# A change to a kernel

A Trainium2 kernel in raw Bass for eight cores. Each change is traced through the code before it is run; then its result is given, and at the end why.

## The inputs

From the reference program:

~~~python
D_MODEL = 1024
BATCH = 4
SEQ = 4096
DEPTH = 1
N_HEADS_A = 8
HEAD_DIM_A = 64
V_DIM_A = 2 * HEAD_DIM_A
QK_WIDTH_A = N_HEADS_A * 2 * HEAD_DIM_A
WIDTH_A = N_HEADS_A * V_DIM_A
Q_BLOCK = 128
CHUNK = 128
N_GROUPS_B = 8
GROUP_DIM_B = 128
WIDTH_B = N_GROUPS_B * GROUP_DIM_B
SECTION_SIZES = (QK_WIDTH_A, QK_WIDTH_A, WIDTH_A, WIDTH_A, WIDTH_B, WIDTH_B, WIDTH_B, D_MODEL, D_MODEL)
IN_WIDTH = 3 * QK_WIDTH_A + WIDTH_A + 3 * WIDTH_B + 2 * D_MODEL
EPS = 1e-6
SUBLN_EPS = 1e-5
NEG_INF = -1e30
def setup_inputs(seed: int = 0) -> dict:
    key = jax.random.key(seed)
    ks = jax.random.split(key, 20)
    f32 = jnp.float32
    nrm = lambda k, shp, s: jax.random.normal(k, shp, f32) * s
    return {
        "x": jax.random.normal(ks[0], (BATCH, SEQ, D_MODEL), f32),
        "norm_g": 1.0 + nrm(ks[1], (DEPTH, D_MODEL), 0.02),
        "w_in": nrm(ks[2], (DEPTH, D_MODEL, IN_WIDTH), D_MODEL ** -0.5),
        "lam_q1": nrm(ks[3], (DEPTH, HEAD_DIM_A), 0.1),
        "lam_k1": nrm(ks[4], (DEPTH, HEAD_DIM_A), 0.1),
        "lam_q2": nrm(ks[5], (DEPTH, HEAD_DIM_A), 0.1),
        "lam_k2": nrm(ks[6], (DEPTH, HEAD_DIM_A), 0.1),
        "subln_g": 1.0 + nrm(ks[7], (DEPTH, V_DIM_A), 0.02),
        "ln_b_g": 1.0 + nrm(ks[8], (DEPTH, WIDTH_B), 0.02),
        "ln_b_b": nrm(ks[9], (DEPTH, WIDTH_B), 0.02),
        "w_s": nrm(ks[10], (DEPTH, N_GROUPS_B, CHUNK, CHUNK), CHUNK ** -0.5),
        "b_s": 1.0 + nrm(ks[11], (DEPTH, N_GROUPS_B, CHUNK), 0.02),
        "w_a": nrm(ks[12], (DEPTH, WIDTH_A, D_MODEL), WIDTH_A ** -0.5),
        "w_b": nrm(ks[13], (DEPTH, WIDTH_B, D_MODEL), WIDTH_B ** -0.5),
        "w_out": nrm(ks[14], (DEPTH, D_MODEL, D_MODEL), D_MODEL ** -0.5),
        "final_g": 1.0 + nrm(ks[15], (D_MODEL,), 0.02),
    }
~~~

## The kernel

This version passes the check below. Parts that the changes do not touch are left out, as marked.

~~~python
import contextlib
import numpy as np
import ml_dtypes
import concourse.bass as bass
import concourse.mybir as mybir
from concourse.bass_utils import run_bass_kernel_spmd
F32 = mybir.dt.float32
BF16 = mybir.dt.bfloat16
I32 = mybir.dt.int32
AF = mybir.ActivationFunctionType
ALU = mybir.AluOpType
NPBF = ml_dtypes.bfloat16
D = 1024
SEQ = 4096
NB = 32
NOWN = 16
NH = 8
EPS = 1e-6
SUBLN_EPS = 1e-5
LAM_INIT = 0.8 - 0.6 * 1.0
NEG = -30000.0
VW = 130
NX = 10
NP = 4
NWB = 4
WINDOW = [2, 3, 5, 9, 16, 16, 16, 16]
C_Q, C_K, C_V, C_ZA, C_U, C_VB, C_ZB, C_GA, C_GB = [i * 1024 for i in range(9)]
NPROJ = 20
HEADS = [7, 6, 5, 4, 3, 2, 1, 0]
GRAIN = [128, 128, 256, 512, 512, 512, 512, 512]
NDJ = 16
SPAN = {128: 127, 256: 383, 512: 895}
NQUANTA = 8 * NPROJ
def head_steps(h):
    W = WINDOW[h]
    steps = []
    for G in range(4):
        s0 = 4 * G
        for j in range(max(0, s0 - (W - 1)), s0 + 4):
            lo = max(s0, j)
            hi = min(s0 + 3, j + W - 1)
            if hi < lo:
                continue
            for which in range(2):
                steps.append((G, j, which, (lo - s0) * 128, (hi - s0 + 1) * 128, j - s0 if j >= s0 else -1))
    return steps
def bias_column(h, kind, dj):
    return (h * 3 + kind) * NDJ + dj
NBIAS = 3 * NDJ * NH
def segments(h, step):
    G, j, which, c0, c1, i_d = step
    g = GRAIN[h]
    cuts = {c0, c1} | set(range(c0 - c0 % g + g, c1, g))
    if which and i_d >= 0:
        cuts |= {min(c0 + 128, c1)}
    cuts = sorted(cuts)
    out = []
    for a, b in zip(cuts, cuts[1:]):
        block = 4 * G + -(-b // g) * g // 128 - 1
        kind = 2 if which and i_d >= 0 and a < c0 + 128 else which
        out.append((a, b, bias_column(h, kind, block - j)))
    return out
def quanta_of(p):
    steps = head_steps(HEADS[p])
    if p + 1 == NH:
        return [0] * len(steps)
    pe = [0.67 * (s[4] - s[3]) / 512 for s in steps]
    act = [sum(0.18 + 0.00167 * (b - a) for a, b, _ in segments(HEADS[p], s)) for s in steps]
    want = [act[min(n + 1, len(steps) - 1)] - pe[n] for n in range(len(steps))]
    low, high = 0.0, 60.0
    for _ in range(60):
        level = (low + high) / 2
        if sum(max(0.0, (level + x) / 0.216) for x in want) < NQUANTA:
            low = level
        else:
            high = level
    done, owed, out = 0, 0.0, []
    for x in want:
        owed += max(0.0, (high + x) / 0.216)
        n = min(int(owed + 0.5), 8 - done % 8)
        done = min(NQUANTA, done + n)
        owed -= n
        out.append(done)
    out[-1] = NQUANTA
    return out
def tiles():
    return [(half, tg, c4) for half in range(2) for tg in range(4) for c4 in range(4)]
def first_units():
    return [0, 1, 2, 8, 9, 10, 3, 11] + [12, 13, 14, 15] + [u for i in range(4, 8) for u in (i, 12 + i)]
def first_schedule():
    units, done, out = first_units(), 0, []
    for t in range(NB):
        groups = max(0, (t - 2) // 4)
        ready = 0
        while ready < NPROJ and (units[ready] % 4 + 4 * (4 <= units[ready] < 8 or units[ready] >= 16)) < groups:
            ready += 1
        if t >= 8:
            done = min(done + 8, 8 * ready)
        out.append(done)
    return out
def psum_uses():
    order, filled = [0, 1, 2, 3, 7, 4, 5, 6], [0] * 8
    units = [("rw", hf) for hf in range(2)]
    units += [("vb", hf, s) for hf in range(2) for s in range(NOWN)]
    units += [("za",) + x for x in tiles()]
    for n, x in enumerate(tiles()):
        units.append(("u",) + x)
        if n % 2:
            units.append(("ya", n // 2))
    for x in tiles():
        units += [("zb",) + x, ("mix",) + x]
    for br in range(2):
        for x in tiles():
            units += [("y", br) + x, ("g", br) + x]
    units += [("out", hf, s) for s in range(NOWN) for hf in range(2)]
    table = {}
    for k, key in enumerate(units):
        b = order[k % 8]
        table[key] = (b, filled[b])
        filled[b] += 1
    return table
def build_nc():
    nc = bass.Bass("TRN2", target_bir_lowering=False)
    def din(name, shape, dt=F32):
        return nc.dram_tensor(name, list(shape), dt, kind="ExternalInput").ap()
# ... lines 126 to 136 left out
    wst_d = din("w_sT", [8, 128, 128])
# ... lines 138 to 142 left out
    out_d = nc.dram_tensor("out", [NOWN * 128, D], F32, kind="ExternalOutput").ap()
    es = contextlib.ExitStack()
    es1 = contextlib.ExitStack()
    es1a = contextlib.ExitStack()
    es2 = contextlib.ExitStack()
    def sbuf(stack, name, shape, dt):
        return stack.enter_context(nc.sbuf_tensor("sb_" + name, list(shape), dt))
    def semaphore(name):
        return es.enter_context(nc.semaphore(name))
    with es:
        psall = es.enter_context(nc.psum_tensor("psall", [128, 4096], F32))
        def bank(i):
            return psall[:, i * 512:(i + 1) * 512]
        def tbank(i):
            return bank(i).bitcast(BF16)[:, 0:1024].rearrange("p (c t) -> p c t", c=8)
# ... lines 158 to 167 left out
        wsb = sbuf(es, "wsb", [128, 8, 128], BF16)
# ... lines 169 to 174 left out
        ones = sbuf(es, "ones", [128, 128], BF16)
        with es1:
            hT_oth = sbuf(es1, "hT_oth", [128, 8, NOWN * 128], BF16)
            V, KT, QT, wQ, wK, wV = [], [], [], [], [], []
            for b_ in range(2):
                V.append(sbuf(es1, "V%d" % b_, [128, NB, VW], BF16))
                KT.append(sbuf(es1, "KT%d" % b_, [128, SEQ], BF16))
                QT.append(sbuf(es1, "QT%d" % b_, [128, NOWN * 128], BF16))
                wQ.append(sbuf(es1, "wQ%d" % b_, [128, 8, 256], BF16))
                wK.append(sbuf(es1, "wK%d" % b_, [128, 8, 256], BF16))
                wV.append(sbuf(es1, "wV%d" % b_, [128, 8, 256], BF16))
                if b_ == 0:
                    with es1a:
                        xt = [sbuf(es1a, "xt%d" % i, [128, D], F32) for i in range(NX)]
# ... lines 189 to 191 left out
            P = [sbuf(es1, "P%d" % i, [128, 2, 512], BF16) for i in range(NP)]
            fo = [sbuf(es1, "fo%d" % i, [128, 8, VW], F32) for i in range(2)]
            fin = [sbuf(es1, "fin%d" % i, [128, 4, 128], F32) for i in range(2)]
            rl = sbuf(es1, "rl", [128, 12], F32)
            wst = sbuf(es1, "wst", [128, 8, 128], F32)
            tri01 = sbuf(es1, "tri01", [128, 128], F32)
            trim = sbuf(es1, "trim", [128, 128], BF16)
            bias = sbuf(es1, "bias", [128, NBIAS], F32)
            lamv = sbuf(es1, "lamv", [128, 4 * 64], F32)
            junkp = sbuf(es1, "junkp", [128, 64], F32)
        with es2:
            WB = [sbuf(es2, "wh%d" % i, [128, 8, 512], BF16) for i in range(NWB)]
            Z = sbuf(es2, "Z", [128, NOWN, D], BF16)
            YA = sbuf(es2, "YA", [128, 8, NOWN * 128], BF16)
            YB = sbuf(es2, "YB", [128, 8, NOWN * 128], BF16)
            tA = [sbuf(es2, "tA%d" % i, [128, 512], BF16) for i in range(2)]
            tB = [sbuf(es2, "tB%d" % i, [128, 512], BF16) for i in range(2)]
        MT = Z[:].rearrange("p s d -> p (s d)").rearrange("p (c t) -> p c t", c=8)
# ... lines 210 to 212 left out
        s_const = semaphore("s_const")
        s_mask_c = semaphore("s_mask_c")
        s_bias = semaphore("s_bias")
        s_lamv = semaphore("s_lamv")
        s_sgc = semaphore("s_sgc")
        s_gbc = semaphore("s_gbc")
        s_x = [semaphore("s_x%d" % i) for i in range(NX)]
        s_wqkv = [[semaphore("s_w%s%d" % (c, i)) for c in "kqv"] for i in range(2)]
        s_wh = [semaphore("s_wh%d" % i) for i in range(NWB)]
        s_c2 = semaphore("s_c2")
        s_fg = semaphore("s_fg")
        s_xr = [semaphore("s_xr%d" % i) for i in range(NOWN)]
        s_out = semaphore("s_out")
        s_sq = semaphore("s_sq")
        s_ms = semaphore("s_ms")
        s_rt = semaphore("s_rt")
        s_rc = semaphore("s_rc")
        s_xs = semaphore("s_xs")
        s_tp = semaphore("s_tp")
        s_hta = semaphore("s_hta")
        s_htd = semaphore("s_htd")
        s_lamp = semaphore("s_lamp")
        s_lame = semaphore("s_lame")
        s_ssz = semaphore("s_ssz")
        s_vones = semaphore("s_vones")
        s_proj = semaphore("s_proj")
        s_pev = semaphore("s_pev")
        s_pea = semaphore("s_pea")
        s_qk = semaphore("s_qk")
        s_exp = semaphore("s_exp")
        s_pv = semaphore("s_pv")
        s_mask = semaphore("s_mask")
        s_oc = [semaphore("s_oc%d" % i) for i in range(3)]
        s_ch = semaphore("s_ch")
        s_rs = semaphore("s_rs")
        s_full = [semaphore("s_full%d" % i) for i in range(8)]
        s_empty = [semaphore("s_empty%d" % i) for i in range(8)]
        s_wsb = semaphore("s_wsb")
        s_vbs = semaphore("s_vbs")
        s_on = semaphore("s_on")
        s_vn = semaphore("s_vn")
        s_unit = semaphore("s_unit")
        s_fsq = semaphore("s_fsq")
        s_fms = semaphore("s_fms")
        s_frt = semaphore("s_frt")
        s_fo2 = semaphore("s_fo2")
        STEPS = [(p, st) for p in range(NH) for st in head_steps(HEADS[p])]
        DONE = [d for p in range(NH) for d in quanta_of(p)]
        FIRST = [sum(1 for p, _ in STEPS if p < q) for q in range(NH + 1)]
        NSTEPS = len(STEPS)
        MASKED = [sum(1 for _, s in STEPS[:n] if s[5] >= 0 and not s[2]) for n in range(NSTEPS + 1)]
        PVS = [sum(1 for _, s in STEPS[:n] if s[5] < 0 or s[2] or s[4] - s[3] > 128) for n in range(NSTEPS + 1)]
        def group_of(n):
            return 4 * STEPS[n][0] + STEPS[n][1][0]
        LAST_IN = {}
        for n, (p, (G, j, which, c0, c1, i_d)) in enumerate(STEPS):
# ... lines 269 to 272 left out
        USE = psum_uses()
        WSRC = [(w_in_d, C_VB), (w_in_d, C_VB + 512), (w_in_d, C_ZA), (w_in_d, C_ZA + 512),
# ... lines 275 to 278 left out
        LAST_OF = [("vb", hf, NOWN - 1) for hf in range(2)]
        LAST_OF += [(job, half, 3, 3) for job in ("za", "u", "zb") for half in range(2)]
        LAST_OF += [("g", br, half, 3, 3) for br in range(2) for half in range(2)]
        JOB_OF = [0, 1, 2, 3, 4, 5, 6, 7, 8, 8, 9, 9, 10, 10, 11, 11, 12, 12]
        def hT_blk(bi):
            return (hT_own, bi) if bi < NOWN else (hT_oth, bi - NOWN)
        def oreg(i, m):
            r = 2 * i + m
            return psall[:, (4 + r // 3) * 512 + (r % 3) * VW:(4 + r // 3) * 512 + (r % 3 + 1) * VW], r // 3
        FIRST_UNITS = first_units()
        def evicted(p, u):
            return NPROJ // 2 + NPROJ * (p - 1) + u + 1
        def full(eng, key):
            b, used = USE[key]
            eng.wait_ge(s_full[b], used + 1)
        def emptied(eng, key):
            b, used = USE[key]
            eng.wait_ge(s_empty[b], used + 1)
        def gate_read(eng, a):
            if a < 32:
                eng.wait_ge(s_unit, a + 1)
            else:
                br, n = divmod(a - 32, 32)
                emptied(eng, ("y", br) + tiles()[n])
        def ht_done(eng, t):
            if t % 2 == 0:
                eng.wait_ge(s_hta, t // 2 + 1)
            else:
                eng.wait_ge(s_htd, t // 2 + 1)
        def sp_program():
            e = nc.sync
            for t in range(NB):
# ... lines 311 to 313 left out
                if t == NX:
                    e.dma_start(out=sgc[:], in_=sgc_d[:, :]).then_inc(s_sgc, 16)
                    e.dma_start(out=lamv[:], in_=lam_d[:].partition_broadcast(128)).then_inc(s_lamv, 16)
                    e.dma_start(out=trim[:], in_=tri_d[:, :]).then_inc(s_mask_c, 16)
                    e.dma_start(out=bias[:], in_=bias_d[:, :]).then_inc(s_bias, 16)
                if t >= NX:
                    e.wait_ge(s_xs, t - NX + 1)
                e.dma_start(out=xt[t % NX][:], in_=x_d[t * 128:(t + 1) * 128, :]).then_inc(s_x[t % NX], 16)
            e.dma_start(out=wst[:], in_=wst_d.rearrange("g s t -> s g t")).then_inc(s_c2, 16)
            e.dma_start(out=tri01[:], in_=tri01_d[:, :]).then_inc(s_c2, 16)
            e.dma_start(out=c3[:].rearrange("p g t -> p (g t)"), in_=bs_d[:].partition_broadcast(128)).then_inc(s_c2, 16)
            e.dma_start(out=lng[:], in_=lng_d[:, :]).then_inc(s_c2, 16)
            e.dma_start(out=lnb[:], in_=lnb_d[:, :]).then_inc(s_c2, 16)
            full(e, ("ya", NOWN - 1))
            for s in range(8):
# ... lines 329 to 339 left out
            e.wait_ge(s_out, 16 * 2 * NOWN)
        def pool_program():
            e = nc.gpsimd
            def v_ones(b_):
                e.memset(V[b_][:, :, 128:129], 1.0).then_inc(s_vones, 1)
                e.memset(V[b_][:, :, 129:130], 0.0).then_inc(s_vones, 1)
            def pair_weights(pp):
                hp = HEADS[2 * pp] // 2
                for wt, c0, s_w in ((wK, C_K, 0), (wQ, C_Q, 1), (wV, C_V, 2)):
                    e.dma_start(out=wt[pp % 2][:], in_=w_in_d[:, c0 + hp * 256:c0 + (hp + 1) * 256].rearrange(
                        "(dc p) c -> p dc c", p=128)).then_inc(s_wqkv[pp % 2][s_w], 16)
            def gate_weights(n, ch):
                src, c0 = WSRC[n]
                e.dma_start(out=WB[n % NWB][:, :, ch * 256:(ch + 1) * 256],
                            in_=src[:, c0 + ch * 256:c0 + (ch + 1) * 256].rearrange(
                                "(dc p) c -> p dc c", p=128)).then_inc(s_wh[n % NWB], 16)
            v_ones(0)
            e.wait_ge(s_x[0], 16)
            pair_weights(0)
            e.wait_ge(s_hta, NOWN)
            e.wait_ge(s_htd, NOWN)
            v_ones(1)
            pair_weights(1)
            e.wait_ge(s_mask_c, 16)
            step_weights = 0
            for n, (p, (G, j, which, c0, c1, i_d)) in enumerate(STEPS):
                if n == FIRST[p] and p in (2, 4):
                    e.wait_ge(s_proj, NPROJ * p)
                    pair_weights(p // 2 + 1)
                if p == NH - 1 and step_weights < 8:
                    if step_weights == 0:
                        e.wait_ge(s_proj, NPROJ * NH)
                    gate_weights(step_weights // 2, step_weights % 2)
                    step_weights += 1
                if i_d >= 0 and not which:
                    e.wait_ge(s_exp, n + 1)
                    blk = P[n % NP][:, :, c0:c0 + 128]
                    e.tensor_tensor(out=blk, in0=blk, in1=trim[:, :].unsqueeze(1).to_broadcast([128, 2, 128]),
                                    op=ALU.mult).then_inc(s_mask, 1)
            for n in range(NWB, len(WSRC)):
                full(e, LAST_OF[JOB_OF[n - NWB]])
                for ch in range(2):
                    gate_weights(n, ch)
        def pe_program():
            e = nc.tensor
            def transposes(t):
                e.wait_ge(s_xs, t + 1)
                if t >= 4:
                    ht_done(e, t - 4)
                for dc in range(8):
                    mm = e.transpose(tbank(t % 4)[:, dc, :], xs[t % 2][:, dc * 128:(dc + 1) * 128], ident[:])
                mm.then_inc(s_tp, 1)
            def quantum(p, k):
                u, q = divmod(k, 8)
                b = 7
                if p == 0:
                    i = u
                    u = FIRST_UNITS[i]
                    b = 4 + i % 4
                    if q == 0 and i >= 4:
                        e.wait_ge(s_pea if i % 2 else s_pev, (i - 4) // 2 + 1)
                    if q == 0:
                        for t in range(4 * (u % 4), 4 * (u % 4) + 4):
                            ht_done(e, t + NOWN * (4 <= u < 8 or u >= 16))
                elif q == 0:
                    e.wait_ge(s_pev, evicted(p, u) - 1)
                w0 = HEADS[p] % 2 * 128
                wi = p // 2 % 2
                if q == 0 and p % 2 == 0 and u in (0, 8, 12):
                    e.wait_ge(s_wqkv[wi][{0: 0, 8: 1, 12: 2}[u]], 16 * (p // 4 + 1))
                if u < 12:
                    wt = wK[wi] if u < 8 else wQ[wi]
                    tg = u if u < 8 else u - 8
                    ht = hT_own if tg < 4 else hT_oth
                    lo = (tg % 4) * 512
                    mm = e.matmul(bank(b), lhsT=wt[:, q, w0:w0 + 128], rhs=ht[:, q, lo:lo + 512],
                                  start=(q == 0), stop=(q == 7))
                else:
                    b4 = q // 2
                    ht, lb = hT_blk((u - 12) * 4 + b4)
                    for dc in range(4 * (q % 2), 4 * (q % 2) + 4):
                        mm = e.matmul(bank(b)[:, b4 * 128:(b4 + 1) * 128], lhsT=ht[:, dc, lb * 128:(lb + 1) * 128],
                                      rhs=wV[wi][:, dc, w0:w0 + 128], start=(dc == 0), stop=(dc == 7))
                if q == 7:
                    mm.then_inc(s_proj, 1)
            def qk(n):
                p, (G, j, which, c0, c1, i_d) = STEPS[n]
                bi = NOWN * which + j
                if n == 0:
                    e.wait_ge(s_pev, NPROJ // 2)
                    e.wait_ge(s_pea, NPROJ // 2)
                elif n == FIRST[p]:
                    e.wait_ge(s_pev, evicted(p, 11))
                if n >= 2:
                    e.wait_ge(s_exp, n - 1)
                for m in range(2):
                    S = bank(2 * (n % 2) + m)
                    mm = e.matmul(S[:, c0:c1], lhsT=KT[p % 2][64 * m:64 * m + 64, bi * 128:(bi + 1) * 128],
                                  rhs=QT[p % 2][64 * m:64 * m + 64, G * 512 + c0:G * 512 + c1], start=True, stop=True)
                mm.then_inc(s_qk, 1)
            begun = set()
            def pv_block(n, i):
                p, (G, j, which, c0, c1, i_d) = STEPS[n]
                g = 4 * p + G
                for m in range(2):
                    reg, ob = oreg(i, m)
                    first = (g, ob) not in begun
                    begun.add((g, ob))
                    if g and first:
                        e.wait_ge(s_oc[ob], g)
                    mm = e.matmul(reg, lhsT=P[n % NP][:, m, i * 128:(i + 1) * 128], rhs=V[p % 2][:, NOWN * which + j, :],
                                  start=first, stop=False, skip_group_check=True)
                return mm
            def pv(n):
                p, (G, j, which, c0, c1, i_d) = STEPS[n]
                if n == 0:
                    e.wait_ge(s_vones, 2)
                elif n == FIRST[p]:
                    e.wait_ge(s_vones, 4)
                    e.wait_ge(s_pev, evicted(p, 19))
                if which and i_d >= 0:
                    e.wait_ge(s_mask, MASKED[n])
                    mm = pv_block(n - 1, i_d)
                if PVS[n + 1] > PVS[n]:
                    e.wait_ge(s_exp, n + 1)
                for i in range(c0 // 128, c1 // 128):
                    if which or i != i_d:
                        mm = pv_block(n, i)
                if PVS[n + 1] > PVS[n]:
                    mm.then_inc(s_pv, 1)
            e.wait_ge(s_const, 16)
            sched = first_schedule()
            for t in range(NB):
                transposes(t)
                for k in range(sched[t - 1] if t else 0, sched[t]):
                    quantum(0, k)
            for k in range(sched[-1], NQUANTA):
                quantum(0, k)
            qk(0)
            for n in range(NSTEPS):
# ... lines 480 to 488 left out
                if not late:
                    pv(n)
            def ready(key):
                b, used = USE[key]
                if used:
                    e.wait_ge(s_empty[b], used)
                elif 4 <= b < 7:
                    e.wait_ge(s_oc[b - 4], 4 * NH)
                return b
            def channel_major(key, wt, srcT, c4, tg):
                b = ready(key)
                for dc in range(8):
                    mm = e.matmul(bank(b), lhsT=wt[:, dc, c4 * 128:(c4 + 1) * 128],
                                  rhs=srcT[:, dc, tg * 512:(tg + 1) * 512], start=(dc == 0), stop=(dc == 7))
                mm.then_inc(s_full[b], 1)
            e.wait_ge(s_exp, NSTEPS)
            e.wait_ge(s_pev, evicted(NH - 1, NPROJ - 1))
            e.wait_ge(s_wsb, 1)
            for hf in range(2):
                b = ready(("rw", hf))
                e.matmul(bank(b), lhsT=ones[:], rhs=wsb[:, 4 * hf:4 * hf + 4, :], start=True, stop=True
                         ).then_inc(s_full[b], 1)
            for hf in range(2):
                e.wait_ge(s_wh[hf], 32)
                for s in range(NOWN):
                    b = ready(("vb", hf, s))
                    for dc in range(8):
                        mm = e.matmul(bank(b), lhsT=hT_own[:, dc, s * 128:(s + 1) * 128], rhs=WB[hf][:, dc, :],
                                      start=(dc == 0), stop=(dc == 7))
                    mm.then_inc(s_full[b], 1)
            for half, tg, c4 in tiles():
                if tg == 0 and c4 == 0:
                    e.wait_ge(s_wh[2 + half], 32)
                channel_major(("za", half, tg, c4), WB[2 + half], hT_own, c4, tg)
            for n, (half, tg, c4) in enumerate(tiles()):
# ... lines 524 to 526 left out
                if n % 2:
# ... lines 528 to 530 left out
                    for cc in range(8):
                        mm = e.transpose(tbank(b)[:, cc, :], o_n[:, s, cc * 128:(cc + 1) * 128], ident[:])
                    mm.then_inc(s_full[b], 1)
            for half, tg, c4 in tiles():
                if tg == 0 and c4 == 0:
# ... lines 536 to 540 left out
                for i in range(4):
                    mm = e.matmul(bank(b)[:, i * 128:(i + 1) * 128], lhsT=Z[:, 4 * tg + i, g * 128:(g + 1) * 128],
                                  rhs=wsb[:, g, :], start=True, stop=True)
                mm.then_inc(s_full[b], 1)
            for br in range(2):
                srcT = YB if br else YA
# ... lines 547 to 561 left out
            for s in range(NOWN):
                e.wait_ge(s_unit, 32 + 16 + 4 * (s // 4) + 4)
                for hf in range(2):
                    b = ready(("out", hf, s))
                    for ec in range(8):
                        mm = e.matmul(bank(b), lhsT=MT[:, ec, s * 128:(s + 1) * 128], rhs=WB[hf][:, ec, :],
                                      start=(ec == 0), stop=(ec == 7))
                    mm.then_inc(s_full[b], 1)
        def act_program():
            e = nc.scalar
            def square(t):
                c4 = 4 * t
                e.wait_ge(s_x[t % NX], 16 * (t // NX + 1))
                if t:
                    e.wait_ge(s_sq, t)
                e.activation(out=junk[:], in_=xt[t % NX][:], func=AF.Square,
                             accum_out=st0[:, c4:c4 + 1]).then_inc(s_sq, 1)
            def root(t):
                c4 = 4 * t
                e.wait_ge(s_ms, t + 1)
                e.activation(out=st0[:, c4 + 2:c4 + 3], in_=st0[:, c4 + 1:c4 + 2], func=AF.Sqrt).then_inc(s_rt, 1)
            def evict(t):
                e.wait_ge(s_tp, t + 1)
                ht, lb = hT_blk(t)
                e.activation(out=ht[:, :, lb * 128:(lb + 1) * 128], in_=tbank(t % 4),
                             func=AF.Copy).then_inc(s_hta, 1)
            def proj_evict(i):
                u = FIRST_UNITS[i]
                e.wait_ge(s_proj, i + 1)
                if u < 12:
                    dst = KT if u < 8 else QT
                    lo = u * 512 if u < 8 else (u - 8) * 512
                    ins = e.activation(out=dst[0][:, lo:lo + 512], in_=bank(4 + i % 4), func=AF.Copy)
                else:
                    vg = u - 12
                    ins = e.activation(out=V[0][:, vg * 4:(vg + 1) * 4, 0:128],
                                       in_=bank(4 + i % 4).rearrange("p (b e) -> p b e", b=4), func=AF.Copy)
                ins.then_inc(s_pea, 1)
            sched = first_schedule()
            done = 0
            for i in range(NB + 4):
                if i < NB:
                    square(i)
                if 0 <= i - 1 < NB:
                    root(i - 1)
                if 0 <= i - 3 < NB and (i - 3) % 2 == 0:
                    evict(i - 3)
                units = sched[i - 4] // 8 if i >= 4 else 0
                for k in range(done, units):
                    if k % 2:
                        proj_evict(k)
                done = units
            for k in range(done, NPROJ):
                if k % 2:
                    proj_evict(k)
            e.wait_ge(s_htd, NOWN)
            e.wait_ge(s_lamp, 2)
            e.activation(out=lamw[:, 2:4], in_=lamw[:, 0:2], func=AF.Exp).then_inc(s_lame, 1)
            e.wait_ge(s_bias, 16)
            for n, (p, step) in enumerate(STEPS):
                e.wait_ge(s_qk, n + 1)
                if n >= NP:
                    e.wait_ge(s_pv, PVS[n - NP + 2])
                S = psall[:, (n % 2) * 1024:(n % 2 + 1) * 1024].rearrange("p (m n) -> p m n", m=2)
                for a, b, col in segments(HEADS[p], step):
# ... lines 627 to 637 left out
            for job, dst, func in (("za", YA, AF.Silu), ("u", YB, AF.Gelu_apprx_tanh)):
                for half, tg, c4 in tiles():
                    b, used = USE[(job, half, tg, c4)]
                    e.wait_ge(s_full[b], used + 1)
                    e.activation(out=dst[:, half * 4 + c4, tg * 512:(tg + 1) * 512], in_=bank(b),
                                 func=func).then_inc(s_empty[b], 1)
            a = 0
            for key, func in [(("zb",) + x, AF.Silu) for x in tiles()] + [
# ... lines 646 to 648 left out
                if a >= 2:
                    gate_read(e, a - 2)
                e.activation(out=tA[a % 2][:], in_=bank(b), func=func).then_inc(s_empty[b], 1)
                a += 1
            def final_root(s):
                e.wait_ge(s_fms, s + 1)
                e.activation(out=fst[:, 5 * s + 3:5 * s + 4], in_=fst[:, 5 * s + 2:5 * s + 3], func=AF.Sqrt,
                             scale=1.0 / D, bias=epsc[:, 0:1]).then_inc(s_frt, 1)
            for s in range(NOWN):
                for hf in range(2):
# ... lines 659 to 666 left out
        def dve_program():
            e = nc.vector
            steps = [0]
            def then_next(ins):
                steps[0] += 1
                ins.then_inc(s_ch, 1)
                e.wait_ge(s_ch, steps[0])
            def rsqrt_magic(xin, yout, tmp):
                then_next(e.tensor_scalar(out=yout.bitcast(I32), in0=xin.bitcast(I32), scalar1=1, scalar2=None,
                                          op0=ALU.arith_shift_right))
                then_next(e.tensor_scalar(out=yout.bitcast(I32), in0=yout.bitcast(I32), scalar1=-1,
                                          scalar2=0x5f3759df, op0=ALU.mult, op1=ALU.add))
                for _ in range(3):
                    then_next(e.tensor_tensor(out=tmp, in0=yout, in1=yout, op=ALU.mult))
                    then_next(e.tensor_tensor(out=tmp, in0=tmp, in1=xin, op=ALU.mult))
                    then_next(e.tensor_scalar(out=tmp, in0=tmp, scalar1=-0.5, scalar2=1.5, op0=ALU.mult, op1=ALU.add))
                    then_next(e.tensor_tensor(out=yout, in0=yout, in1=tmp, op=ALU.mult))
# ... lines 684 to 689 left out
            def mean_square(t):
                c4 = 4 * t
                e.wait_ge(s_sq, t + 1)
                e.tensor_scalar(out=st0[:, c4 + 1:c4 + 2], in0=st0[:, c4:c4 + 1], scalar1=1.0 / D, scalar2=EPS,
                                op0=ALU.mult, op1=ALU.add).then_inc(s_ms, 1)
            def normalize(t):
                c4 = 4 * t
                e.wait_ge(s_rt, t + 1)
                e.reciprocal(out=st0[:, c4 + 3:c4 + 4], in_=st0[:, c4 + 2:c4 + 3]).then_inc(s_rc, 1)
                e.wait_ge(s_rc, t + 1)
                if t >= 2:
                    e.wait_ge(s_tp, t - 1)
                e.scalar_tensor_tensor(out=xs[t % 2][:], in0=xt[t % NX][:], scalar=st0[:, c4 + 3:c4 + 4], in1=gbc[:],
                                       op0=ALU.mult, op1=ALU.mult).then_inc(s_xs, 1)
            def evict(t):
                e.wait_ge(s_tp, t + 1)
                ht, lb = hT_blk(t)
                e.tensor_copy(out=ht[:, :, lb * 128:(lb + 1) * 128], in_=tbank(t % 4)).then_inc(s_htd, 1)
            def proj_evict(p, u):
                b = 7
                e.wait_ge(s_proj, NPROJ * p + u + 1)
                if p == 0:
                    b = 4 + u % 4
                    u = FIRST_UNITS[u]
                if u < 12:
                    dst = KT if u < 8 else QT
                    lo = u * 512 if u < 8 else (u - 8) * 512
                    e.tensor_copy(out=dst[p % 2][:, lo:lo + 512], in_=bank(b)).then_inc(s_pev, 1)
                else:
                    vg = u - 12
                    e.tensor_copy(out=V[p % 2][:, vg * 4:(vg + 1) * 4, 0:128],
                                  in_=bank(b).rearrange("p (b e) -> p b e", b=4)).then_inc(s_pev, 1)
            def out_copy(g, ob, n):
                e.wait_ge(s_pv, PVS[n + 1])
                k = 2 if ob == 2 else 3
                e.tensor_copy(out=fo[g % 2][:, 3 * ob:3 * ob + k, :].rearrange("p r e -> p (r e)"),
                              in_=psall[:, (4 + ob) * 512:(4 + ob) * 512 + k * VW]).then_inc(s_oc[ob], 1)
            NPIECES = 7
            def finalize(g, k):
# ... lines 729 to 754 left out
            for i in range(NB + 4):
# ... lines 756 to 761 left out
                if i == 24:
# ... lines 763 to 766 left out
                    e.scalar_tensor_tensor(out=junkp[:, 0:64], in0=lamv[:, 128:192], scalar=1.0, in1=lamv[:, 192:256],
                                           op0=ALU.mult, op1=ALU.mult, accum_out=lamw[:, 1:2]).then_inc(s_lamp, 1)
                units = sched[i - 4] // 8 if i >= 4 else 0
                for k in range(done, units):
                    if k % 2 == 0:
                        proj_evict(0, k)
                done = units
            for k in range(done, NPROJ):
                if k % 2 == 0:
                    proj_evict(0, k)
            e.wait_ge(s_hta, NOWN)
# ... lines 778 to 780 left out
            e.wait_ge(s_sgc, 16)
            then_next(e.tensor_scalar(out=sgc[:], in0=sgc[:], scalar1=1.0 - LAM_INIT, scalar2=None, op0=ALU.mult))
            e.wait_ge(s_c2, 80)
            e.tensor_tensor(out=wsb[:], in0=wst[:], in1=tri01[:, :].unsqueeze(1).to_broadcast([128, 8, 128]),
                            op=ALU.mult).then_inc(s_wsb, 1)
            piece = NPIECES
            for n in range(NSTEPS):
# ... lines 788 to 813 left out
            for hf in range(2):
                b, used = USE[("rw", hf)]
                e.wait_ge(s_full[b], used + 1)
                for g in range(4 * hf, 4 * hf + 4):
                    ins = e.scalar_tensor_tensor(out=c3[:, g, :], in0=bank(b)[:, g % 4 * 128:(g % 4 + 1) * 128],
                                                 scalar=lnb[:, g:g + 1], in1=c3[:, g, :], op0=ALU.mult, op1=ALU.add)
                ins.then_inc(s_empty[b], 1)
            for hf in range(2):
                for s in range(NOWN):
# ... lines 823 to 868 left out
            for br in range(2):
                for half, tg, c4 in tiles():
# ... lines 871 to 874 left out
                    if br == 0:
                        e.tensor_tensor(out=m_t, in0=tA[a % 2][:], in1=bank(by), op=ALU.mult).then_inc(s_empty[by], 1)
                    else:
                        n = a - 64
# ... lines 879 to 886 left out
            def final_scale(s):
                e.wait_ge(s_frt, s + 1)
                then_next(e.reciprocal(out=fst[:, 5 * s + 4:5 * s + 5], in_=fst[:, 5 * s + 3:5 * s + 4]))
                for hf in range(2):
                    xh = xr[s][:, hf * 512:(hf + 1) * 512]
                    e.scalar_tensor_tensor(out=xh, in0=xh, scalar=fst[:, 5 * s + 4:5 * s + 5],
                                           in1=fgb[:, hf * 512:(hf + 1) * 512], op0=ALU.mult,
                                           op1=ALU.mult).then_inc(s_fo2, 1)
            e.wait_ge(s_fg, 16)
            for s in range(NOWN + 2):
# ... lines 897 to 900 left out
                if s < NOWN:
                    e.wait_ge(s_xr[s], 16)
                    for hf in range(2):
                        b, used = USE[("out", hf, s)]
                        e.wait_ge(s_full[b], used + 1)
                        xh = xr[s][:, hf * 512:(hf + 1) * 512]
                        e.tensor_tensor(out=xh, in0=xh, in1=bank(b), op=ALU.add).then_inc(s_empty[b], 1)
                if s == NOWN:
                    final_scale(s - 2)
# ... lines 910 to 918 left out
def _core_order(p):
    own = [2 * s + p for s in range(NOWN)]
    oth = [2 * s + 1 - p for s in range(NOWN)]
    return own, oth
# ... lines 923 to 936 left out
    wst = np.ascontiguousarray(np.asarray(w_s, f32)[0].transpose(0, 2, 1))
# ... lines 938 to 940 left out
    tri01 = (ki[:, None] <= ki[None, :]).astype(f32)
# ... lines 942 to 948 left out
        bias = np.zeros((128, NBIAS), f32)
# ... lines 950 to 962 left out
def assemble(results):
    out = np.zeros((4, SEQ, D), np.float32)
    for c in range(8):
        b, p = c // 2, c % 2
        own, _ = _core_order(p)
        r = np.asarray(results[c]["out"]).reshape(NOWN, 128, D)
        ov = out[b].reshape(NB, 128, D)
        for s, blk in enumerate(own):
            ov[blk] = r[s]
    return out
def kernel(**inputs):
    nc = build_nc()
    in_maps = make_in_maps(**inputs)
    res = run_bass_kernel_spmd(nc, in_maps, core_ids=list(range(8)))
    return assemble(res.results)
~~~

## The check

Each version is built for the chip and then run in the instruction-level simulator with its race detector on. The run must end, and the outputs must be finite and agree with the reference within bounds. A version can fail by a data race, a semaphore race, a deadlock, NaN or inf, wrong values, a read of memory that it has not written, or a refusal by the build. The simulator fills memory that was never written with NaN and refuses most reads of bytes that still belong to an earlier tile.

## Change 1, to the kernel above

~~~diff
--- before.py
+++ after.py
@@ -25,12 +25,12 @@
 NWB = 4
 WINDOW = [2, 3, 5, 9, 16, 16, 16, 16]
 C_Q, C_K, C_V, C_ZA, C_U, C_VB, C_ZB, C_GA, C_GB = [i * 1024 for i in range(9)]
-NPROJ = 20
+NPROJ = [28, 12, 28, 12, 28, 12, 28, 12]
+PROJ0 = [sum(NPROJ[:p]) for p in range(9)]
 HEADS = [7, 6, 5, 4, 3, 2, 1, 0]
 GRAIN = [128, 128, 256, 512, 512, 512, 512, 512]
 NDJ = 16
 SPAN = {128: 127, 256: 383, 512: 895}
-NQUANTA = 8 * NPROJ
 def head_steps(h):
     W = WINDOW[h]
     steps = []
@@ -64,13 +64,14 @@
     steps = head_steps(HEADS[p])
     if p + 1 == NH:
         return [0] * len(steps)
+    total = 8 * NPROJ[p + 1]
     pe = [0.67 * (s[4] - s[3]) / 512 for s in steps]
     act = [sum(0.18 + 0.00167 * (b - a) for a, b, _ in segments(HEADS[p], s)) for s in steps]
     want = [act[min(n + 1, len(steps) - 1)] - pe[n] for n in range(len(steps))]
     low, high = 0.0, 60.0
     for _ in range(60):
         level = (low + high) / 2
-        if sum(max(0.0, (level + x) / 0.216) for x in want) < NQUANTA:
+        if sum(max(0.0, (level + x) / 0.216) for x in want) < total:
             low = level
         else:
             high = level
@@ -78,26 +79,33 @@
     for x in want:
         owed += max(0.0, (high + x) / 0.216)
         n = min(int(owed + 0.5), 8 - done % 8)
-        done = min(NQUANTA, done + n)
+        done = min(total, done + n)
         owed -= n
         out.append(done)
-    out[-1] = NQUANTA
+    out[-1] = total
     return out
 def tiles():
     return [(half, tg, c4) for half in range(2) for tg in range(4) for c4 in range(4)]
 def first_units():
-    return [0, 1, 2, 8, 9, 10, 3, 11] + [12, 13, 14, 15] + [u for i in range(4, 8) for u in (i, 12 + i)]
+    return [0, 1, 2, 8, 9, 10, 3, 11] + list(range(12, 20)) + [u for i in range(4, 8) for u in (i, 12 + 2 * i, 13 + 2 * i)]
+def unit_blocks(u):
+    if u < 12:
+        return range(4 * (u % 8), 4 * (u % 8) + 4)
+    return range(2 * (u - 12), 2 * (u - 12) + 2)
 def first_schedule():
     units, done, out = first_units(), 0, []
     for t in range(NB):
-        groups = max(0, (t - 2) // 4)
         ready = 0
-        while ready < NPROJ and (units[ready] % 4 + 4 * (4 <= units[ready] < 8 or units[ready] >= 16)) < groups:
+        while ready < NPROJ[0] and unit_blocks(units[ready])[-1] + 3 <= t:
             ready += 1
-        if t >= 8:
-            done = min(done + 8, 8 * ready)
+        if t >= 7:
+            done = min(done + 9, 8 * ready)
         out.append(done)
     return out
+def v_slots(pp):
+    return pp % 2, (1 if pp == 0 else 2)
+def v_slot(p):
+    return v_slots(p // 2)[1 - p % 2]
 def psum_uses():
     order, filled = [0, 1, 2, 3, 7, 4, 5, 6], [0] * 8
     units = [("rw", hf) for hf in range(2)]
@@ -175,9 +183,14 @@
         ones = sbuf(es, "ones", [128, 128], BF16)
         with es1:
             hT_oth = sbuf(es1, "hT_oth", [128, 8, NOWN * 128], BF16)
-            V, KT, QT, wQ, wK, wV = [], [], [], [], [], []
+            V3 = sbuf(es1, "V", [128, 3, NB, VW], BF16)
+            tri01 = sbuf(es1, "tri01", [128, 128], F32)
+            trim = sbuf(es1, "trim", [128, 128], BF16)
+            bias = sbuf(es1, "bias", [128, NBIAS], F32)
+            lamv = sbuf(es1, "lamv", [128, 4 * 64], F32)
+            junkp = sbuf(es1, "junkp", [128, 64], F32)
+            KT, QT, wQ, wK, wV = [], [], [], [], []
             for b_ in range(2):
-                V.append(sbuf(es1, "V%d" % b_, [128, NB, VW], BF16))
                 KT.append(sbuf(es1, "KT%d" % b_, [128, SEQ], BF16))
                 QT.append(sbuf(es1, "QT%d" % b_, [128, NOWN * 128], BF16))
                 wQ.append(sbuf(es1, "wQ%d" % b_, [128, 8, 256], BF16))
@@ -193,12 +206,7 @@
             fo = [sbuf(es1, "fo%d" % i, [128, 8, VW], F32) for i in range(2)]
             fin = [sbuf(es1, "fin%d" % i, [128, 4, 128], F32) for i in range(2)]
             rl = sbuf(es1, "rl", [128, 12], F32)
-            wst = sbuf(es1, "wst", [128, 8, 128], F32)
-            tri01 = sbuf(es1, "tri01", [128, 128], F32)
-            trim = sbuf(es1, "trim", [128, 128], BF16)
-            bias = sbuf(es1, "bias", [128, NBIAS], F32)
-            lamv = sbuf(es1, "lamv", [128, 4 * 64], F32)
-            junkp = sbuf(es1, "junkp", [128, 64], F32)
+            wst = fo[1][:].rearrange("p r e -> p (r e)")[:, 0:1024].rearrange("p (g t) -> p g t", g=8)
         with es2:
             WB = [sbuf(es2, "wh%d" % i, [128, 8, 512], BF16) for i in range(NWB)]
             Z = sbuf(es2, "Z", [128, NOWN, D], BF16)
@@ -287,7 +295,11 @@
             return psall[:, (4 + r // 3) * 512 + (r % 3) * VW:(4 + r // 3) * 512 + (r % 3 + 1) * VW], r // 3
         FIRST_UNITS = first_units()
         def evicted(p, u):
-            return NPROJ // 2 + NPROJ * (p - 1) + u + 1
+            return PROJ0[p] - NPROJ[0] // 2 + u + 1
+        def v_out(p, u):
+            lo, hi = v_slots(p // 2)
+            t = unit_blocks(u)[0]
+            return V3[:, lo:hi + 1:hi - lo, t:t + 2, 0:128]
         def full(eng, key):
             b, used = USE[key]
             eng.wait_ge(s_full[b], used + 1)
@@ -319,7 +331,9 @@
                 if t >= NX:
                     e.wait_ge(s_xs, t - NX + 1)
                 e.dma_start(out=xt[t % NX][:], in_=x_d[t * 128:(t + 1) * 128, :]).then_inc(s_x[t % NX], 16)
-            e.dma_start(out=wst[:], in_=wst_d.rearrange("g s t -> s g t")).then_inc(s_c2, 16)
+            e.wait_ge(s_xs, NB)
+            e.wait_ge(s_tp, NB)
+            e.dma_start(out=wst, in_=wst_d.rearrange("g s t -> s g t")).then_inc(s_c2, 16)
             e.dma_start(out=tri01[:], in_=tri01_d[:, :]).then_inc(s_c2, 16)
             e.dma_start(out=c3[:].rearrange("p g t -> p (g t)"), in_=bs_d[:].partition_broadcast(128)).then_inc(s_c2, 16)
             e.dma_start(out=lng[:], in_=lng_d[:, :]).then_inc(s_c2, 16)
@@ -340,9 +354,10 @@
             e.wait_ge(s_out, 16 * 2 * NOWN)
         def pool_program():
             e = nc.gpsimd
-            def v_ones(b_):
-                e.memset(V[b_][:, :, 128:129], 1.0).then_inc(s_vones, 1)
-                e.memset(V[b_][:, :, 129:130], 0.0).then_inc(s_vones, 1)
+            def v_ones():
+                for i in range(3):
+                    e.memset(V3[:, i, :, 128:129], 1.0).then_inc(s_vones, 1)
+                    e.memset(V3[:, i, :, 129:130], 0.0).then_inc(s_vones, 1)
             def pair_weights(pp):
                 hp = HEADS[2 * pp] // 2
                 for wt, c0, s_w in ((wK, C_K, 0), (wQ, C_Q, 1), (wV, C_V, 2)):
@@ -353,22 +368,21 @@
                 e.dma_start(out=WB[n % NWB][:, :, ch * 256:(ch + 1) * 256],
                             in_=src[:, c0 + ch * 256:c0 + (ch + 1) * 256].rearrange(
                                 "(dc p) c -> p dc c", p=128)).then_inc(s_wh[n % NWB], 16)
-            v_ones(0)
+            v_ones()
             e.wait_ge(s_x[0], 16)
             pair_weights(0)
             e.wait_ge(s_hta, NOWN)
             e.wait_ge(s_htd, NOWN)
-            v_ones(1)
             pair_weights(1)
             e.wait_ge(s_mask_c, 16)
             step_weights = 0
             for n, (p, (G, j, which, c0, c1, i_d)) in enumerate(STEPS):
                 if n == FIRST[p] and p in (2, 4):
-                    e.wait_ge(s_proj, NPROJ * p)
+                    e.wait_ge(s_proj, PROJ0[p])
                     pair_weights(p // 2 + 1)
                 if p == NH - 1 and step_weights < 8:
                     if step_weights == 0:
-                        e.wait_ge(s_proj, NPROJ * NH)
+                        e.wait_ge(s_proj, PROJ0[NH])
                     gate_weights(step_weights // 2, step_weights % 2)
                     step_weights += 1
                 if i_d >= 0 and not which:
@@ -399,8 +413,8 @@
                     if q == 0 and i >= 4:
                         e.wait_ge(s_pea if i % 2 else s_pev, (i - 4) // 2 + 1)
                     if q == 0:
-                        for t in range(4 * (u % 4), 4 * (u % 4) + 4):
-                            ht_done(e, t + NOWN * (4 <= u < 8 or u >= 16))
+                        for t in unit_blocks(u):
+                            ht_done(e, t)
                 elif q == 0:
                     e.wait_ge(s_pev, evicted(p, u) - 1)
                 w0 = HEADS[p] % 2 * 128
@@ -415,19 +429,19 @@
                     mm = e.matmul(bank(b), lhsT=wt[:, q, w0:w0 + 128], rhs=ht[:, q, lo:lo + 512],
                                   start=(q == 0), stop=(q == 7))
                 else:
-                    b4 = q // 2
-                    ht, lb = hT_blk((u - 12) * 4 + b4)
-                    for dc in range(4 * (q % 2), 4 * (q % 2) + 4):
-                        mm = e.matmul(bank(b)[:, b4 * 128:(b4 + 1) * 128], lhsT=ht[:, dc, lb * 128:(lb + 1) * 128],
-                                      rhs=wV[wi][:, dc, w0:w0 + 128], start=(dc == 0), stop=(dc == 7))
+                    b2 = q // 4
+                    ht, lb = hT_blk(unit_blocks(u)[b2])
+                    for dc in range(2 * (q % 4), 2 * (q % 4) + 2):
+                        mm = e.matmul(bank(b)[:, b2 * 256:(b2 + 1) * 256], lhsT=ht[:, dc, lb * 128:(lb + 1) * 128],
+                                      rhs=wV[wi][:, dc, :], start=(dc == 0), stop=(dc == 7))
                 if q == 7:
                     mm.then_inc(s_proj, 1)
             def qk(n):
                 p, (G, j, which, c0, c1, i_d) = STEPS[n]
                 bi = NOWN * which + j
                 if n == 0:
-                    e.wait_ge(s_pev, NPROJ // 2)
-                    e.wait_ge(s_pea, NPROJ // 2)
+                    e.wait_ge(s_pev, NPROJ[0] // 2)
+                    e.wait_ge(s_pea, NPROJ[0] // 2)
                 elif n == FIRST[p]:
                     e.wait_ge(s_pev, evicted(p, 11))
                 if n >= 2:
@@ -447,16 +461,15 @@
                     begun.add((g, ob))
                     if g and first:
                         e.wait_ge(s_oc[ob], g)
-                    mm = e.matmul(reg, lhsT=P[n % NP][:, m, i * 128:(i + 1) * 128], rhs=V[p % 2][:, NOWN * which + j, :],
+                    mm = e.matmul(reg, lhsT=P[n % NP][:, m, i * 128:(i + 1) * 128], rhs=V3[:, v_slot(p), NOWN * which + j, :],
                                   start=first, stop=False, skip_group_check=True)
                 return mm
             def pv(n):
                 p, (G, j, which, c0, c1, i_d) = STEPS[n]
                 if n == 0:
-                    e.wait_ge(s_vones, 2)
-                elif n == FIRST[p]:
-                    e.wait_ge(s_vones, 4)
-                    e.wait_ge(s_pev, evicted(p, 19))
+                    e.wait_ge(s_vones, 6)
+                elif n == FIRST[p] and p % 2 == 0:
+                    e.wait_ge(s_pev, evicted(p, 27))
                 if which and i_d >= 0:
                     e.wait_ge(s_mask, MASKED[n])
                     mm = pv_block(n - 1, i_d)
@@ -473,7 +486,7 @@
                 transposes(t)
                 for k in range(sched[t - 1] if t else 0, sched[t]):
                     quantum(0, k)
-            for k in range(sched[-1], NQUANTA):
+            for k in range(sched[-1], 8 * NPROJ[0]):
                 quantum(0, k)
             qk(0)
             for n in range(NSTEPS):
@@ -502,7 +515,7 @@
                                   rhs=srcT[:, dc, tg * 512:(tg + 1) * 512], start=(dc == 0), stop=(dc == 7))
                 mm.then_inc(s_full[b], 1)
             e.wait_ge(s_exp, NSTEPS)
-            e.wait_ge(s_pev, evicted(NH - 1, NPROJ - 1))
+            e.wait_ge(s_pev, evicted(NH - 1, 11))
             e.wait_ge(s_wsb, 1)
             for hf in range(2):
                 b = ready(("rw", hf))
@@ -593,9 +606,8 @@
                     lo = u * 512 if u < 8 else (u - 8) * 512
                     ins = e.activation(out=dst[0][:, lo:lo + 512], in_=bank(4 + i % 4), func=AF.Copy)
                 else:
-                    vg = u - 12
-                    ins = e.activation(out=V[0][:, vg * 4:(vg + 1) * 4, 0:128],
-                                       in_=bank(4 + i % 4).rearrange("p (b e) -> p b e", b=4), func=AF.Copy)
+                    ins = e.activation(out=v_out(0, u), in_=bank(4 + i % 4).rearrange("p (b h e) -> p h b e", b=2, h=2),
+                                       func=AF.Copy)
                 ins.then_inc(s_pea, 1)
             sched = first_schedule()
             done = 0
@@ -611,7 +623,7 @@
                     if k % 2:
                         proj_evict(k)
                 done = units
-            for k in range(done, NPROJ):
+            for k in range(done, NPROJ[0]):
                 if k % 2:
                     proj_evict(k)
             e.wait_ge(s_htd, NOWN)
@@ -707,7 +719,7 @@
                 e.tensor_copy(out=ht[:, :, lb * 128:(lb + 1) * 128], in_=tbank(t % 4)).then_inc(s_htd, 1)
             def proj_evict(p, u):
                 b = 7
-                e.wait_ge(s_proj, NPROJ * p + u + 1)
+                e.wait_ge(s_proj, PROJ0[p] + u + 1)
                 if p == 0:
                     b = 4 + u % 4
                     u = FIRST_UNITS[u]
@@ -716,9 +728,8 @@
                     lo = u * 512 if u < 8 else (u - 8) * 512
                     e.tensor_copy(out=dst[p % 2][:, lo:lo + 512], in_=bank(b)).then_inc(s_pev, 1)
                 else:
-                    vg = u - 12
-                    e.tensor_copy(out=V[p % 2][:, vg * 4:(vg + 1) * 4, 0:128],
-                                  in_=bank(b).rearrange("p (b e) -> p b e", b=4)).then_inc(s_pev, 1)
+                    e.tensor_copy(out=v_out(p, u), in_=bank(b).rearrange("p (b h e) -> p h b e", b=2, h=2)
+                                  ).then_inc(s_pev, 1)
             def out_copy(g, ob, n):
                 e.wait_ge(s_pv, PVS[n + 1])
                 k = 2 if ob == 2 else 3
@@ -771,7 +782,7 @@
                     if k % 2 == 0:
                         proj_evict(0, k)
                 done = units
-            for k in range(done, NPROJ):
+            for k in range(done, NPROJ[0]):
                 if k % 2 == 0:
                     proj_evict(0, k)
             e.wait_ge(s_hta, NOWN)
@@ -781,7 +792,7 @@
             e.wait_ge(s_sgc, 16)
             then_next(e.tensor_scalar(out=sgc[:], in0=sgc[:], scalar1=1.0 - LAM_INIT, scalar2=None, op0=ALU.mult))
             e.wait_ge(s_c2, 80)
-            e.tensor_tensor(out=wsb[:], in0=wst[:], in1=tri01[:, :].unsqueeze(1).to_broadcast([128, 8, 128]),
+            e.tensor_tensor(out=wsb[:], in0=wst, in1=tri01[:, :].unsqueeze(1).to_broadcast([128, 8, 128]),
                             op=ALU.mult).then_inc(s_wsb, 1)
             piece = NPIECES
             for n in range(NSTEPS):
~~~

### Trace

1. The diff in order.
   - Constants: `NPROJ` becomes a list, 28 for even p and 12 for odd, with prefix sums `PROJ0` = 0, 28, 40, 68, 80, 108, 120, 148, 160. `quanta_of` uses `total`.
   - `first_units`, `unit_blocks` and `first_schedule`: V units now cover two token blocks for both heads of a pair. The schedule may add 9 quanta per t, from t = 7.
   - `v_slots`/`v_slot`: three V slots in `V3` replace two V buffers.
   - SBUF: `V3`, `tri01`, `trim`, `bias`, `lamv` and `junkp` move before the `es1a` scope. `wst` becomes a view of `fo[1]`.
   - `evicted`, `v_out`: counts and output view.
   - SP: two waits before the `wst` DMA. Pool: six memsets at the start, `PROJ0` waits.
   - PE: V matmuls 256 wide, new waits in `qk` and `pv`. ACT and DVE: V evictions through `v_out`.

2. Slots. `v_slots` gives pairs 0..3 (0,1), (1,2), (0,2), (1,2). `v_slot(p)` for p = 0..7 is 1, 0, 2, 1, 2, 0, 2, 1. Even p is an odd head (`HEADS[0]` = 7), whose weights are columns 128:256, so h = 1. The rearrange `"p (b h e) -> p h b e"` sends h = 1 to the second slot, `hi`, and `v_slot(0)` = `v_slots(0)[1]` = 1. The slices 0:2:1, 1:3:1 and 0:3:2 each pick two slots. Heads and slots agree.

3. Is a live slot overwritten? Pair 1 is projected during p = 1, which reads slot 0, and writes slots 1 and 2; slot 1 was p = 0's. Pair 2 is projected during p = 3 (reads 1) and writes 0 and 2, last read by p = 1 and p = 2. Pair 3 is projected during p = 5 (reads 0) and writes 1 and 2, last read by p = 3 and p = 4. V units come after 12 K/Q units, so p−1's delayed PVs precede them on PE. The Trainium skill's TensorE page states that matmuls start and complete in program order, so DVE's `e.wait_ge(s_proj, PROJ0[p] + u + 1)` covers those reads.

4. V matmul. q = 0..3 takes `b2` = 0 with dc 0-1, 2-3, 4-5, 6-7; q = 4..7 takes `b2` = 1. Output columns are 0:256 and 256:512. The second `start` comes after the first group has ended, and its clear affects bits, not data. Unit 12 covers blocks 0, 1; unit 19 covers 14, 15; unit 20 covers 16, 17 through `hT_oth`; unit 27 covers 30, 31. `v_out` writes tokens t:t+2, and `pv` reads `NOWN * which + j`, the same numbering. Every block is written.

5. Eviction counts. With 28 first units, DVE takes 14 and ACT 14, and `qk(0)` waits 14 on each. `evicted(1, 0) - 1` = 28 − 14 + 0 = 14, the state before the first unit of p = 1. `evicted(2, 27)` = 40 − 14 + 28 = 54, all of pair 1's V. `evicted(7, 11)` = 148 − 14 + 12 = 146 = 160 − 14, the final total. For odd p, no V wait is needed: its V was complete before p − 1 began, by that pair's even wait.

6. Weights. At `FIRST[2]` Pool waits for 40, when p = 0 and p = 1 have finished with `wi` 0; at `FIRST[4]` for 80, when p = 2 and 3 have finished with `wi` 1. These counts are met earlier, since p is projected during p − 1. PE's waits of 16 and 32 on `s_wqkv` match pairs 0/1 and 2/3, and only even p uses V weights. `gate_weights` waits for 160, which is past the last read of `hT_oth`.

7. Can the 9-per-t schedule deadlock? Unit k finishes at t0; `sched[t0-1]` ≤ 8k+7, so `sched[t0+2]` ≤ 8k+34, and unit k+4 (quantum 8k+32) may begin at t0+2. It then waits for the eviction of k, which ACT or DVE issues in its iteration t0+4. ACT needs there `evict(t0+1)` at most, and `root(t0+3)`, which needs DVE's statistics. DVE's loop heads are left out; a `normalize(t0+3)` there would wait for `s_tp` ≥ t0+2, met by `transposes(t0+1)`. PE has issued `transposes(t0+2)` already. No cycle appears in the printed lines. Readiness, last block + 3 ≤ t, equals the old rule.

8. SBUF addresses, counted from the start of es1 in bytes. `hT_oth` 0-32768, `V3` (3·32·130·2 = 24960) to 57728, the five small tensors to 61312, `KT0` to `wV0` to 85888. From 85888 `es1a` holds xt, 40960 bytes, to 126848, then the left-out rest. After it closes: `KT1`, `QT1` and weights to 110464, `P` to 118656, `fo[0]` to 122816, `fo[1]` to 126976, `fin` to 131072, then `rl`. The small tensors loaded at t = 10 and the early memsets thus lie outside xt.

9. `wst` takes 122816-126912: most of `xt[9]` and 64 bytes of whatever follows. SP now waits for `s_xs` = 32 and `s_tp` = 32. The first means every normalize has read xt (and the gain) and, through `s_rt`, `s_ms` and `s_sq`, every square has finished; the second means every transpose has read xs. Whichever tensor lies there, the DMA is ordered.

10. Does `fo[1]` get overwritten before `wst` is read? `out_copy` for g = 1 follows the `wsb` multiply on the same DVE queue, and this write-after-read is ordered by waits: `out_copy` for g = 0, issued after the multiply, increments `s_oc`, PE waits for that before its g = 1 matmuls into that bank, and `out_copy` for g = 1 waits on `s_pv` for those matmuls. Ones in `fo` come only from `out_copy`, later. The multiply waits `s_c2` = 80, five DMAs.

11. Other reuse. `pair_weights(1)` waits for all 32 evictions, so xt is free. ACT waits `s_htd` before exp writes `P`. In es2, `WB` equals `hT_oth`; `Z` 32768-65536 covers `V3`, `trim`, `bias` and part of `KT0`. ACT writes Z after a `vb` fill, and PE has by then waited `s_exp` = `NSTEPS` and the mask counts, so ACT's bias reads and Pool's trim reads are done. `tA` at 131072 covers `rl`, whose last DVE use precedes the DVE `s_empty` increments that lead to `zb`.

12. Space. Before, the `wst` load at 119232 was not held back, which suggests `es1a` ended at or below it, so its unseen rest is at most about 12.3 KiB. Now `es1a` may end near 139000, against 135168 for es2: a growth of a few KiB at most. The total cannot be formed because lines 158-174 are left out.

13. Operands: the V evictions have three free dimensions, 2 × 2 × 128, from PSUM to SBUF on ACT and DVE; the SBUF page describes 4-D operand patterns, so they fit. Memsets on Pool touch SBUF only, in columns 128:130, disjoint from the evictions, and `pv(0)` waits for all 6.

14. No fault follows from the printed lines. The riskiest new access is the `wst` load into the former `xt[9]`, closed by `e.wait_ge(s_xs, NB)` and `e.wait_ge(s_tp, NB)`. The remaining doubt is the space total and left-out loop lines. The forecast is a pass.

Verdict before the run: it passes the check (chance of passing: 79 in 100).

### Result

The version deadlocked.

~~~text
DeadlockException: Deadlock detected!
simulate(): machine quiescent with 5 timeline(s) still parked — deadlock:
  Core 0: PE waits for DVE, DVE waits for PE.
  Core 0: PE is stuck at I-8087 (EventSemaphore, just before kernel.py:451): s_pev (Sem158) is 145 and must be >= 146. DVE I-15145 (TensorCopy, kernel.py:729) would add 1, but comes 1 instruction after I-15144, where DVE is stuck.
  Core 0: DVE is stuck at I-15144 (EventSemaphore, just before kernel.py:729): s_proj (Sem157) is 159 and must be >= 160. PE I-8091 (Matmult, kernel.py:429) would add 1, but comes 4 instructions after I-8087, where PE is stuck.
  Core 0: PL is stuck at I-443 (EventSemaphore, just before kernel.py:368): s_proj (Sem157) is 159 and must be >= 160. PE I-8091 (Matmult, kernel.py:429) would add 1, but comes 4 instructions after I-8087, where PE is stuck.
  Core 0: ACT is stuck at I-13232 (EventSemaphore, just before kernel.py:639): s_qk (Sem160) is 492 and must be >= 493. PE I-8090 (Matmult, kernel.py:451) would add 1, but comes 3 instructions after I-8087, where PE is stuck; 37 more instructions would add to it.
  Core 0: SP is stuck at I-110 (EventSemaphore, just before kernel.py:343): s_full1 (Sem170) is 0 and must be >= 15. PE I-8399 (Matmult, kernel.py:522) would add 1, but comes 312 instructions after I-8087, where PE is stuck; 42 more instructions would add to it.
~~~

## Trying a fix

PE waits at `e.wait_ge(s_pev, evicted(p, 11))` in `qk(FIRST[7])`: 148 - 14 + 12 = 146, with 145 reached. DVE, about to evict unit 11 of p = 7, waits for `s_proj` 160, with 159 reached. The missing increment, I-8091 at line 429, directly follows the `qk` matmul I-8090. So that `qk` is issued in the last step of p = 6 ahead of that step's quanta, and 95 of the 96 were done before. With 20 units, unit 11 ended at quantum 96 of 160. The new 12 in `NPROJ` makes it the last unit, while `out[-1] = total` allows its end in that last step. Odd projections must finish one step earlier. Lowering the wait would race on QT, so the schedule is the place.

~~~diff
--- before.py
+++ after.py
@@ -84,4 +84,6 @@
         out.append(done)
     out[-1] = total
+    if NPROJ[p + 1] == 12:
+        out[-2] = total
     return out
 def tiles():
~~~

The 96th quantum moves before the blocking `qk`. The per-step cap keeps the move inside unit 11, since 95 cannot be reached in one step from below 88. DVE already reached this eviction without help from the last step, so its order should hold. The projections for p = 1, 3 and 5 got past the same wait and likely keep their schedule. The second phase, laid over the moved tensors, has not run yet; it is the remaining risk, and a modest one. Chance of passing: 88 in 100.

The patched version passed the check.

The run confirms the schedule as the fault: the patch cures the cycle by issuing one quantum a step earlier in p = 6. The lines of the loop over `NSTEPS` that issue `qk` and the quanta are left out; that `qk` comes first is read from the order of I-8087, I-8090 and I-8091. The patched version was not run on a chip. "Lowering the wait would race on QT" was not shown: `qk(FIRST[7])` has G = 0 and reads `QT` columns 0:256, unit 8's; unit 11 writes 1536:2048, first read at G = 3, so `qk` is another place to mend.

## Why change 1 failed

A wait on an in-order engine may count only work whose chain of producers needs nothing issued behind that wait. The rule comes from PE's queue: the eviction that `qk` awaits needs PE's own matmul. In the passing kernel eight V units followed unit 11, awaited not in `qk` but in `pv`, by `evicted(p, 19)`, and they took up the end of the schedule. Heads 7, 5 and 3 (p = 0, 2, 4) exceed 96 quanta at level 0 and fill early. For p = 6 the wanted sum at level 0 is about 90.6, short of 96, so the level is raised and the quanta are spread up to the last step. A chip would hang too: by the code, PE's matmul sits behind a wait that needs it.

The trace in hindsight. Step 5 fell short. It computed, correctly, `evicted(7, 11)` as "146 = 160 − 14, the final total" and stopped at the arithmetic. A wait for the final total asks whether every quantum has been issued before it on PE, and that was assumed. The diff printed `out[-1] = total`, which permits quanta in the last step. The code printed `qk(0)` ahead of the loop and `act[min(n + 1, len(steps) - 1)] - pe[n]`, which pairs the quanta of step n with the exp of step n + 1. A hand run of `quanta_of(6)` leaves one quantum for the last step: 94.8 rounds to 95.

Step 7 looked for a deadlock only in the first phase, and step 1 listed `total` without a later trace of `quanta_of`. The counts themselves hold, 146 included. Step 14's "No fault follows from the printed lines" is false: the lines named above already pointed to the cycle. The patched version passed with the slots, weights and memory layout of the change untouched, so the doubt about space in steps 12 and 14 was not the fault.

To carry over. When a change shortens a list of work interleaved with a consumer on one in-order engine, check that a wait for what is now the last item still comes after that item's issue, for each schedule the interleaving produces, the shortest above all.
